# A change to a kernel

A Trainium2 kernel in raw Bass. Each change is traced through the code before it is run; then its result is given, and at the end why.

## The inputs

From the reference program:

~~~python
D_MODEL = 1024
BATCH = 1
SEQ = 256
DEPTH = 2
HEAD_DIM = 64
N_MIX_HEADS = 12
SWA_KV_HEADS = 3
SWA_WINDOW = 128
DIL_GROUPS = ((128, 1), (512, 4), (2048, 16))
DIL_HEADS = 4
MAX_DIL = 16
N_MEM = 256
MEM_HEADS = 4
BLOCK = 128
N_BUCKETS = 32
MAX_DISTANCE = 2048
D_FF = 3584
N_EXPERTS = 8
TOP_K = 2
EPS = 1e-5
NEG = -1e30
SWA_IN = N_MIX_HEADS * HEAD_DIM + 2 * SWA_KV_HEADS * HEAD_DIM + MEM_HEADS * HEAD_DIM
DIL_IN = len(DIL_GROUPS) * 3 * DIL_HEADS * HEAD_DIM + MEM_HEADS * HEAD_DIM
SWA_CAT = N_MIX_HEADS * HEAD_DIM + MEM_HEADS * HEAD_DIM
DIL_CAT = DIL_HEADS * HEAD_DIM + MEM_HEADS * HEAD_DIM
kernel_name = "hybrid_swa_sink_dilated_moe_trunk"
_drawn_inputs = setup_inputs
def setup_inputs(seed: int = 0) -> dict:
    key = jax.random.key(seed)
    ks = iter(jax.random.split(key, 32))
    f32 = jnp.float32
    n_even, n_odd = (DEPTH + 1) // 2, DEPTH // 2
    def nrm(shape, scale):
        return jax.random.normal(next(ks), shape, f32) * scale
    def gain(shape):
        return 1.0 + nrm(shape, 0.02)
    d = D_MODEL
    return {
        "x": nrm((BATCH, SEQ, d), 1.0),
        "mem": nrm((BATCH, N_MEM, d), 1.0),
        "rel_bias_table": nrm((N_BUCKETS, N_MIX_HEADS), 0.2),
        "mem_norm": gain((d,)),
        "norm_mix": gain((DEPTH, d)),
        "norm_ffn": gain((DEPTH, d)),
        "final_norm": gain((d,)),
        "swa_w_in": nrm((n_even, d, SWA_IN), d ** -0.5),
        "swa_sinks": nrm((n_even, N_MIX_HEADS), 0.5),
        "swa_w_mem_kv": nrm((n_even, d, 2 * MEM_HEADS * HEAD_DIM), d ** -0.5),
        "swa_w_out": nrm((n_even, SWA_CAT, d), SWA_CAT ** -0.5),
        "dil_w_in": nrm((n_odd, d, DIL_IN), d ** -0.5),
        "dil_w_mem_kv": nrm((n_odd, d, 2 * MEM_HEADS * HEAD_DIM), d ** -0.5),
        "dil_w_out": nrm((n_odd, DIL_CAT, d), DIL_CAT ** -0.5),
        "ffn_gate": nrm((n_even, d, D_FF), d ** -0.5),
        "ffn_up": nrm((n_even, d, D_FF), d ** -0.5),
        "ffn_down": nrm((n_even, D_FF, d), D_FF ** -0.5),
        "router": nrm((n_odd, d, N_EXPERTS), d ** -0.5),
        "moe_gate": nrm((n_odd, N_EXPERTS, d, D_FF), d ** -0.5),
        "moe_up": nrm((n_odd, N_EXPERTS, d, D_FF), d ** -0.5),
        "moe_down": nrm((n_odd, N_EXPERTS, D_FF, d), D_FF ** -0.5),
    }
def setup_inputs(seed=0):
    import zlib
    import numpy as np
    out = dict(_drawn_inputs(seed))
    spreads = {}
    factors = {'mem_norm': 6.672,
     'norm_mix': 5.164,
     'final_norm': 7.513,
     'swa_sinks': 6.37,
     'norm_ffn': 3.579}
    for name, (base, spread) in spreads.items():
        noise = np.random.default_rng([zlib.crc32(name.encode()), seed]).standard_normal(out[name].shape)
        drawn = base * np.exp(spread * noise) if base else spread * noise
        out[name] = __import__('jax').numpy.asarray(drawn.astype(out[name].dtype))
    for name, factor in factors.items():
        out[name] = (out[name] * factor).astype(out[name].dtype)
    return out
~~~

## The kernel

This version passes the check below. Parts that the changes do not touch are left out, as marked.

~~~python
from contextlib import ExitStack
import numpy as np
import concourse.bass as bass
from concourse import mybir
F32 = mybir.dt.float32
F32R = mybir.dt.float32r
I32 = mybir.dt.int32
ACT = mybir.ActivationFunctionType
ALU = mybir.AluOpType
AX = mybir.AxisListType
P = 128
D = 1024
# ... lines 13 to 16 left out
FCH = 512
STEPS = DFF // FCH
FT = FCH // P
# ... lines 20 to 33 left out
HALF = P // 2
# ... lines 35 to 44 left out
FFN_UNITS = STEPS * 6
PAIR_UNITS = 2 * FFN_UNITS
ROUNDS = PAIR_UNITS // RAW
def plan_units():
    first, n, ffn = [], 0, None
    for name, _, rows, _ in CHUNKS:
        if name == "di" and ffn is None:
            ffn, n = n, n + FFN_UNITS
        first.append(n)
        n += rows // 4
    return first, ffn, n
FIRST, FFN0, MOE0 = plan_units()
# ... lines 57 to 69 left out
def shape_constants():
# ... lines 71 to 84 left out
    c[:, 5 * P + 97:5 * P + 105] = [P, HALF] * PAIRS
# ... lines 86 to 109 left out
def wait(eng, sem, value):
    if not isinstance(value, int) or value > 0:
        eng.wait_ge(sem, value)
def free(ap, *dims):
    return bass.AP(ap.tensor, ap.offset, [list(ap.ap[0])] + [list(d) for d in dims])
def trunk(nc, x, mem, rel_bias_table, mem_norm, norm_mix, norm_ffn, final_norm, swa_w_in, swa_sinks,
# ... lines 116 to 127 left out
    with ctx:
        def sb(name, shape, dt=F32, scope=ctx):
            return scope.enter_context(nc.sbuf_tensor(name, shape, dt))
        def sem(name):
            return ctx.enter_context(nc.semaphore(name))
# ... lines 133 to 150 left out
        ident, anti, before, ones, iota1 = (mats[:, i * P:(i + 1) * P] for i in range(5))
# ... lines 152 to 163 left out
        with ExitStack() as glu:
            thi = sb("thi", [P, FT, SEQ], F32R, scope=glu)
            tlo = sb("tlo", [P, FT, SEQ], F32R, scope=glu)
# ... lines 167 to 174 left out
            small_h = sb("small_h", [P, 2, FT * HALF], scope=glu)
            put = sb("put", [P, 2, SEQ], F32R, scope=glu)
            gate = sb("gate", [P, 2], scope=glu)
            both_halves = sb("both_halves", [P, HALF], scope=glu)
# ... lines 179 to 191 left out
        ps = ctx.enter_context(nc.psum_tensor("ps", [P, 8, 512], F32))
        x_in, ident_in, const_in, out_done = sem("x_in"), sem("ident_in"), sem("const_in"), sem("out_done")
        first_in, first_hi, first_lo = sem("first_in"), sem("first_hi"), sem("first_lo")
        mem_in = [sem("mem_in0"), sem("mem_in1")]
        onehot_in, table_in, sink_in, rw_in = sem("onehot_in"), sem("table_in"), sem("sink_in"), sem("rw_in")
        gain_in, x_gain_in = [sem("gain_in0"), sem("gain_in1")], sem("x_gain_in")
        mem_gain_in, mem_gain_turned, mem_gain_ready = (
            sem("mem_gain_in"), sem("mem_gain_turned"), sem("mem_gain_ready"))
        eps_set, warm_set = sem("eps_set"), sem("warm_set")
        raw_full = [sem(f"raw_full{i}") for i in range(RAW)]
        hi_ready, lo_ready, units_done = sem("hi_ready"), sem("lo_ready"), sem("units_done")
        table_one, rows_mm, rows_sb, rows_out, bias_in = (
            sem("table_one"), sem("rows_mm"), sem("rows_sb"), sem("rows_out"), sem("bias_in"))
        sq_done, std_done, rstd_done, hn_done = sem("sq_done"), sem("std_done"), sem("rstd_done"), sem("hn_done")
        tr_done, xhi_ready, xlo_ready = sem("tr_done"), sem("xhi_ready"), sem("xlo_ready")
        chunk_done, ev_act, ev_dve, y0_done = sem("chunk_done"), sem("ev_act"), sem("ev_dve"), sem("y0_done")
        qkT_done, qk_ready, s_done, nmr_done, nm_ready = (
            sem("qkT_done"), sem("qk_ready"), sem("s_done"), sem("nmr_done"), sem("nm_ready"))
        p_ready, pT_done, pT_ready, o_done, o_out = (
            sem("p_ready"), sem("pT_done"), sem("pT_ready"), sem("o_done"), sem("o_out"))
        fexp_in, fexp_out, cat_done = sem("fexp_in"), sem("fexp_out"), sem("cat_done")
        dve_chain = sem("dve_chain")
        g_done, silu_ready, act_ready, t_done, thi_ready, tlo_ready = (
            sem("g_done"), sem("silu_ready"), sem("act_ready"), sem("t_done"), sem("thi_ready"), sem("tlo_ready"))
        zero_set, ffn_added = sem("zero_set"), sem("ffn_added")
        xtf_ready, logit_done, top_in, top_exp, rank_in, rank_done, comb_ready, table_ready = (
            sem("xtf_ready"), sem("logit_done"), sem("top_in"), sem("top_exp"), sem("rank_in"), sem("rank_done"),
            sem("comb_ready"), sem("table_ready"))
        nhi_ready, nlo_ready = sem("nhi_ready"), sem("nlo_ready")
        pick_ready, gx_done, put_done, gxhi, gxlo, put_now = (
            sem("pick_ready"), sem("gx_done"), sem("put_done"), sem("gxhi"), sem("gxlo"), sem("put_now"))
# ... lines 223 to 228 stand in the diff
        part_sq, part_ms = sem("part_sq"), sem("part_ms")
        block = ctx.enter_context(nc.Block())
        items = [[], []]
        for i in range(NH):
            items[0].append((i * HD, 768 + i // 4 * HD, 960 + i // 4 * HD))
            base = i // 4 * 768 + i % 4 * HD
            items[1].append((base, base + 256, base + 512))
        for m in range(MH):
            items[0].append((1152 + m * HD, m * HD, 256 + m * HD))
            items[1].append((2304 + m * HD, m * HD, 256 + m * HD))
# ... lines 239 to 242 left out
        B_UA, B_GA, B_UB, B_GB = 0, 2, 1, 3
# ... lines 244 to 257 left out
            return [(t * n + i, i) for i in range(n)]
        def part(x3, half, t):
            return x3[:, 4 * half:4 * half + 4, t * P:(t + 1) * P]
        def four(bank):
            return ps[:, bank, :].rearrange("p (k t) -> p k t", k=4)
        def turned(parity):
            half = slice(parity * P, (parity + 1) * P)
            return thi[:, :, half], tlo[:, :, half]
        def turned_last(t):
            tile = slice(t * P, (t + 1) * P)
# ... lines 268 to 275 stand in the diff
            return (act_h, silu)[part][:, 1, :].rearrange("p (k t) -> p k t", k=FT)
        def pair_unit(pair, i):
            return MOE0 + PAIR_UNITS * pair + i + 1
        def two(bank):
            return ps[:, bank, :].rearrange("p (k t) -> p k t", k=2)
        K2 = SWA_IN
        def keys_twice(t):
            dst = free(proj[:, t, K2:K2 + 1], (2 * HD, 3), (HD, 2), (1, HD))
            col = 768 - CHUNKS[C_SI + 1][3]
            return dst, free(ps[:, 4 + 2 * ((C_SI + 1) % 2) + t, col:col + 1], (HD, 3), (0, 2), (1, HD))
# ... lines 286 to 291 left out
        def _(sp):
# ... lines 293 to 333 left out
            def load_steps(pair, a, b):
# ... lines 335 to 342 left out
                load_two(MOE0 + PAIR_UNITS - 4, r, moe_out, a + 2 * STEPS - 2)
                load_two(MOE0 + PAIR_UNITS - 2, r, moe_out, b + 2 * STEPS - 2)
# ... lines 345 to 397 left out
        def _(act):
# ... lines 399 to 402 left out
            def cut(c, rounds):
                act.wait_ge(raw_full[c % RAW], 16 * uses(c, rounds))
                wait(act, units_done, c + RAW * rounds - HIS + 1)
                act.activation(whi[:, c % HIS, 0:span(c)], raw[:, c % RAW, 0:span(c)], ACT.Copy).then_inc(hi_ready, 1)
            def cut_upto(n):
                while nxt[0] < n:
                    cut(nxt[0], 0)
                    nxt[0] += 1
            def preload(func):
                column = 48 + preloads[0]
                preloads[0] += 1
                act.activation(stats[:, column:column + 1], ident[:, 0:1], func)
# ... lines 415 to 426 left out
            def xT_hi(op, t):
# ... lines 428 to 433 left out
                for b, half in token_banks(op, t):
                    act.wait_ge(tr_done, TR0[op] + b + 1)
                    act.activation(part(xhi, half, t), four(b), ACT.Copy).then_inc(xhi_ready, 1)
            def mem_hi(half):
                for t in range(TILES):
                    b = 2 * t + half
                    act.wait_ge(tr_done, TR0[T_MEM] + b + 1)
                    for j in range(4):
                        kt = 4 * half + j
                        last = act.activation(xhi[:, kt, t * P:(t + 1) * P], ps[:, b, j * P:(j + 1) * P], ACT.Copy,
                                              scale=mem_gain[:, kt:kt + 1])
                    last.then_inc(xhi_ready, 1)
            def chunk_out(c, dst):
# ... lines 447 to 450 left out
                if c == C_SI + 1:
                    act.activation(*keys_twice(0), ACT.Copy, scale=rstd[:, 2 * k:2 * k + 1])
                act.activation(dst, ps[:, chunk_bank(c, 0), 0:CHUNKS[c][1]], ACT.Copy, scale=rstd[:, 2 * k:2 * k + 1])\
                    .then_inc(ev_act, 1)
            def attention(layer):
                base = ITEMS * layer
                for n in range(ITEMS + 1):
                    if n < ITEMS and n % 2 == 0:
# ... lines 459 to 461 left out
                        act.activation(qk[:, pair % 2, :], ps[:, 0, :], ACT.Copy).then_inc(qk_ready, 1)
                    if n >= 1:
                        i = n - 1
                        bank = score_bank(i)
# ... lines 466 to 469 left out
                        for qb, (a, b) in enumerate([(0, w0), (w0, w0 + SEQ)]):
                            scores = probs[:, i % 3, a:b] if i < NH else ps[:, bank, a:b]
# ... lines 472 to 478 left out
            def glu_silu(t, ev, signal, value, scale=1.0):
                act.wait_ge(signal, value)
                act.activation(silu[:, t, :], ps[:, B_G[t], :], ACT.Silu, scale=scale).then_inc(silu_ready, 1)
            def glu_thi(t, ev, unit, dst):
                act.wait_ge(t_done, ev + 1)
                wait(act, units_done, unit)
                act.activation(dst, ps[:, B_G[t], :].rearrange("p (k t) -> p k t", k=FT), ACT.Copy)\
# ... lines 486 to 489 left out
            act.activation(mem_gain, ps[:, 4, 0:KT], ACT.Copy).then_inc(mem_gain_ready, 1)
            act.wait_ge(mem_gain_ready, 1)
            mem_hi(0)
            for j in range(4):
# ... lines 494 to 497 left out
                act.activation(whi[:, 0, j * 512:(j + 1) * 512], raw[:, 0, j * 512:(j + 1) * 512], ACT.Copy)\
# ... lines 499 to 514 left out
            for layer in range(2):
                act.wait_ge(rows_mm, layer + 1)
                act.activation(rows[:, layer, :], ps[0:NH, 4 + layer, 0:RLEN], ACT.Copy, scale=8.0).then_inc(rows_sb, 1)
# ... lines 518 to 535 left out
            preload(ACT.Silu)
            for i in range(4):
                cut(FFN0 + 2 + i, 0)
# ... lines 539 to 543 left out
            def dense_step(s, odd, last=False):
                for i in range(4):
                    cut(FFN0 + 6 * odd + i, s - odd)
                glu_silu(0, s * TILES, g_done, s + 1, rstd[:, 4:5])
                glu_silu(1, s * TILES + 1, units_done, s * 6 + FFN0 + 2, rstd[:, 5:6])
                for i in range(2):
                    cut(FFN0 + 6 * odd + 4 + i, s - odd)
# ... lines 551 to 580 left out
            def route_turned(t):
                for b, half in token_banks(T_ROUTE, t):
                    act.wait_ge(tr_done, TR0[T_ROUTE] + b + 1)
                    act.activation(part(xtf, half, t), four(b), ACT.Copy).then_inc(xtf_ready, 1)
            def n_hi(t):
                act.wait_ge(hn_done, normed(4, t))
                act.activation(nhi[:, t, :], hn[:, t, :], ACT.Copy).then_inc(nhi_ready, 1)
# ... lines 588 to 598 left out
            preload(ACT.Silu)
            def gather_hi(pair):
                for b in range(4):
                    act.wait_ge(gx_done, 4 * pair + b + 1)
                    act.activation(xhi[:, 2 * b:2 * b + 2, 0:P + HALF], two(B_X[b])[:, :, 0:P + HALF], ACT.Copy)\
                        .then_inc(gxhi, 1)
            def put_out(pair):
                act.wait_ge(put_done, pair + 1)
                act.activation(put[:, :, :].rearrange("p o t -> p (o t)"), ps[:, B_PUT, :], ACT.Copy).then_inc(put_now, 1)
                act.activation(gate[:, :], ps[:, B_GATE, 0:2], ACT.Copy).then_inc(put_now, 1)
            def y_hi(odd, b):
                dst = (yhi, yhi_b)[odd]
                act.activation(dst[:, b * 512:(b + 1) * 512], ps[:, B_Y[odd][b], :], ACT.Copy, scale=gate[:, odd:odd + 1])\
                    .then_inc(yhi_ready, 1)
            def large_silu(pair, s, unit):
                act.wait_ge(units_done, unit)
                act.activation(silu[:, 0, :], ps[:, B_GA, :], ACT.Silu).then_inc(silu_a, 1)
            def large_thi(pair, s):
                act.wait_ge(turned_a, STEPS * pair + s + 1)
                act.activation(thi[:, :, 0:P], ps[:, B_GA, :].rearrange("p (k t) -> p k t", k=FT), ACT.Copy)\
                    .then_inc(thi_a, 1)
# ... lines 620 to 628 stand in the diff
            def experts(pair, first=False, final=False):
                r = ROUNDS * pair
                if not first:
                    act.wait_ge(units_done, pair_unit(pair - 1, PAIR_UNITS - 3))
                    for b in range(2):
                        y_hi(0, b)
                    cut(MOE0 + 1, r)
                    cut(MOE0 + 2, r)
                    act.wait_ge(units_done, pair_unit(pair - 1, PAIR_UNITS - 1))
                    for b in range(2):
                        y_hi(1, b)
                for i in range(3, 7):
                    cut(MOE0 + i, r)
                large_silu(pair, 0, pair_unit(pair, 3))
                for i in range(7, 9):
                    cut(MOE0 + i, r)
                large_thi(pair, 0)
                sums_of(0, pair_unit(pair, 5))
                put_out(pair)
                cut(MOE0 + 9, r)
                sums_of(1, pair_unit(pair, 7))
# ... lines 650 to 655 stand in the diff
                        cut(c + i, rs)
                    small_thi(pair, s - 1)
                    for i in range(5, 7):
                        cut(c + i, rs)
                    sums_of(0, unit + 3)
                    for i in range(7, 9):
                        cut(c + i, rs)
                    large_silu(pair, s, unit + 5)
                    for i in range(9, 11):
                        cut(c + i, rs)
                    sums_of(1, unit + 7)
                    for i in range(11, 13):
# ... lines 668 to 673 stand in the diff
                small_thi(pair, STEPS - 1)
                if not final:
                    cut(MOE0 + PAIR_UNITS, r)
                    gather_hi(pair + 1)
            gather_hi(0)
            experts(0, first=True)
            act.wait_ge(pairs_ready, 1)
            middle = act.value_load(jobs_i[0:1, 0:1], min_val=PAIRS - 2, max_val=2 * PAIRS - 2)
            with act.Fori(0, middle) as k:
                experts(k + 1)
            experts(middle + 1, final=True)
            preload(ACT.Sqrt)
            act.wait_ge(units_done, pair_unit(middle + 1, PAIR_UNITS - 3))
# ... lines 687 to 690 left out
            act.wait_ge(units_done, pair_unit(middle + 1, PAIR_UNITS - 1))
# ... lines 692 to 704 left out
        def _(dve):
# ... lines 706 to 711 left out
            def cut(c, rounds):
                dve.wait_ge(hi_ready, c + RAW * rounds + 1)
                wait(dve, units_done, c + RAW * rounds - LOS + 1)
                n = span(c)
                dve.tensor_tensor(wlo[:, c % LOS, 0:n], raw[:, c % RAW, 0:n], whi[:, c % HIS, 0:n].bitcast(F32),
                                  ALU.subtract).then_inc(lo_ready, 1)
            def cut_upto(n):
                while nxt[0] < n:
                    cut(nxt[0], 0)
# ... lines 721 to 726 left out
            def gained(k, t, src, signal, value):
                dve.wait_ge(signal, value)
                wait_gain(k)
                dve.tensor_tensor(hn[:, t, :], src[:, t, :], gain[:, k % 2, :], ALU.mult).then_inc(hn_done, 1)
# ... lines 731 to 733 left out
            def norm(k, t, src):
# ... lines 735 to 737 left out
                dve.scalar_tensor_tensor(hn[:, t, :], src[:, t, :], rstd[:, 2 * k + t:2 * k + t + 1],
                                         gain[:, k % 2, :], ALU.mult, ALU.mult).then_inc(hn_done, 1)
            def xT_lo(op, t):
                for b, half in token_banks(op, t):
                    dve.wait_ge(xhi_ready, TR0[op] + b + 1)
                    dve.tensor_tensor(part(xlo, half, t), four(b), part(xhi, half, t).bitcast(F32), ALU.subtract)\
                        .then_inc(xlo_ready, 1)
            def mem_lo(half):
                dve.wait_ge(mem_gain_ready, 1)
                for t in range(TILES):
                    b = 2 * t + half
                    dve.wait_ge(xhi_ready, TILES * half + t + 1)
                    for j in range(4):
                        kt = 4 * half + j
                        cols = slice(t * P, (t + 1) * P)
                        last = dve.scalar_tensor_tensor(xlo[:, kt, cols], ps[:, b, j * P:(j + 1) * P],
                                                        mem_gain[:, kt:kt + 1], xhi[:, kt, cols].bitcast(F32),
                                                        ALU.mult, ALU.subtract)
                    last.then_inc(xlo_ready, 1)
            def chunk_out(c, dst):
# ... lines 758 to 762 left out
                if c == C_SI + 1:
                    dve.tensor_scalar(*keys_twice(1), own, None, ALU.mult)
                dve.tensor_scalar(dst, ps[:, chunk_bank(c, 1), 0:CHUNKS[c][1]], own, None, ALU.mult).then_inc(ev_dve, 1)
            def chunk_add(c, t):
# ... lines 767 to 771 left out
                dve.tensor_tensor(h[:, t, cols], h[:, t, cols], ps[:, chunk_bank(c, t), :], ALU.add)\
# ... lines 773 to 776 left out
            def attention(layer, factors, weights):
                base = ITEMS * layer
                for n in range(1, ITEMS + 3):
                    i = n - 1
                    if i < ITEMS:
                        dve.wait_ge(s_done, base + i + 1)
                        bank = score_bank(i)
# ... lines 784 to 788 left out
                        for qb, (a, b) in enumerate([(0, w0), (w0, w0 + SEQ)]):
                            most = sm[:, 16 * qb + i:16 * qb + i + 1]
                            if i < NH:
                                last = dve.tensor_tensor_reduce(probs[:, i % 3, a:b], ps[:, bank, a:b],
                                                                bias[:, i, SEQ - (b - a):SEQ], 1.0, LOWEST,
                                                                ALU.add, ALU.max, most)
                            else:
                                last = dve.tensor_reduce(most, ps[:, bank, a:b], AX.X, ALU.max)
                            last.then_inc(nmr_done, 1)
                        dve.wait_ge(nmr_done, 2 * (base + i + 1))
                        dve.tensor_scalar(free(sm[:, 32 + i:33 + i], (16, 2)), free(sm[:, i:i + 1], (16, 2)), -0.125,
                                          None, ALU.mult).then_inc(nm_ready, 1)
# ... lines 801 to 815 left out
            def memory_out(layer, t, dst):
                dve.wait_ge(o_done, 4 * (4 * layer + 4))
                dve.tensor_tensor(dst.rearrange("p (i d) -> p i d", i=MH),
                                  ps[:, 7, t * SEQ:(t + 1) * SEQ].rearrange("p (i d) -> p i d", i=MH),
                                  free(sm[:, 108 + 16 * t:109 + 16 * t], (1, MH), (0, HD)), ALU.mult)\
                    .then_inc(cat_done, 1)
            def factors0():
# ... lines 823 to 827 left out
                link(dve.tensor_scalar(sm[:, 256:268], sm[:, 496:508], -1.0, None, ALU.mult))
# ... lines 829 to 831 left out
            def weights0():
# ... lines 833 to 836 left out
                link(dve.tensor_tensor(tmp, f, den[:, :, 0:NH], ALU.mult))
                link(dve.tensor_tensor(tmp, tmp, es, ALU.add))
                link(dve.reciprocal(tmp, tmp))
                link(dve.tensor_tensor(wts[:, :, 0:NH], f, tmp, ALU.mult))
# ... lines 841 to 848 left out
            def weights1():
# ... lines 850 to 853 left out
                link(dve.tensor_tensor(sm[:, 200:224].rearrange("p (q i) -> p q i", q=2),
                                       sm[:, 128:152].rearrange("p (q i) -> p q i", q=2), den[:, :, 0:NH], ALU.mult))
                link(dve.tensor_tensor(tot, tmp[:, :, 0, :], tmp[:, :, 1, :], ALU.add))
                link(dve.tensor_tensor(tot, tot, tmp[:, :, 2, :], ALU.add))
                link(dve.reciprocal(tot, tot))
                for g in range(3):
                    last = dve.tensor_tensor(wts[:, :, 4 * g:4 * g + 4], f[:, :, g, :], tot, ALU.mult)
                link(last)
            def glu_scaled(t, ev):
                dve.wait_ge(silu_ready, ev + 1)
                dve.scalar_tensor_tensor(act_h[:, t, :], ps[:, B_U[t], :], rstd[:, 4 + t:5 + t], silu[:, t, :], ALU.mult,
                                         ALU.mult).then_inc(act_ready, 1)
            def glu_mul(t, ev):
                dve.wait_ge(silu_ready, ev + 1)
                dve.tensor_tensor(act_h[:, t, :], ps[:, B_U[t], :], silu[:, t, :], ALU.mult).then_inc(act_ready, 1)
            def glu_tlo(t, ev, both):
                hi, lo = both
                dve.wait_ge(thi_ready, ev + 1)
                dve.tensor_tensor(lo, ps[:, B_G[t], :].rearrange("p (k t) -> p k t", k=FT), hi.bitcast(F32),
# ... lines 873 to 903 left out
            for t in range(TILES):
                dve.tensor_tensor(hn[:, t, 0:NH * HD].rearrange("p (i d) -> p i d", i=NH), oraw[:, t, 0:NH, :],
                                  free(sm[:, 96 + 16 * t:97 + 16 * t], (1, NH), (0, HD)), ALU.mult)
# ... lines 907 to 923 left out
            for i in range(4):
                cut(FFN0 + 2 + i, 0)
# ... lines 926 to 930 left out
            def dense_step(s, odd, last=False):
                for i in range(4):
                    cut(FFN0 + 6 * odd + i, s - odd)
                for t in range(TILES):
                    glu_scaled(t, s * TILES + t)
                for i in range(2):
                    cut(FFN0 + 6 * odd + 4 + i, s - odd)
# ... lines 938 to 946 left out
            def ffn_add(t):
# ... lines 948 to 951 left out
                for b in range(2):
                    dve.tensor_tensor(h[:, t, b * 512:(b + 1) * 512], h[:, t, b * 512:(b + 1) * 512],
                                      ps[:, B_Y[t][b], :], ALU.add).then_inc(ffn_added, 1)
# ... lines 955 to 966 left out
            for t in range(TILES):
                link(dve.tensor_tensor(oraw[:, t, 0:NH, :], oraw[:, t, 0:NH, :],
                                       free(sm[:, 96 + 16 * t:97 + 16 * t], (1, NH), (0, HD)), ALU.mult))
                o = oraw[:, t, :, :].rearrange("p i d -> p (i d)")
                link(dve.tensor_tensor(hn[:, t, 0:256], o[:, 0:256], o[:, 256:512], ALU.add))
                dve.tensor_tensor(hn[:, t, 0:256], hn[:, t, 0:256], o[:, 512:NH * HD], ALU.add)
# ... lines 973 to 983 left out
            dve.tensor_tensor(both_halves[:, :], ident[:, 0:HALF], ident[:, HALF:P], ALU.add).then_inc(halves_set, 1)
# ... lines 985 to 1002 left out
            link(dve.tensor_tensor(eq.rearrange("p (t c) -> p t c", t=2), eq.rearrange("p (t c) -> p t c", t=2),
                                   free(tri[:, 0:1], (0, 2), (1, 64)), ALU.mult))
            link(dve.tensor_tensor(gt, gt, eq, ALU.add))
            dve.tensor_reduce(top, l3, AX.X, ALU.max)
            link(dve.tensor_reduce(rank, gt.rearrange("p (t f) -> p t f", f=NE), AX.X, ALU.add))
# ... lines 1008 to 1020 left out
            link(dve.scalar_tensor_tensor(rt[:, 368:384], ps[:, B_RANK, 0:16], 1.0, sel, ALU.add, ALU.mult))
            dve.wait_ge(rank_done, 2)
            dve.tensor_copy(counts, ps[:, B_RANK + 2, 0:NE])
            link(dve.tensor_tensor(ordered, ps[:, B_RANK + 2, 0:NE], tie_break, ALU.add))
            link(dve.tensor_tensor(less.rearrange("p (e f) -> p e f", f=NE), free(ordered[:, 0:1], (0, NE), (1, NE)),
                                   free(ordered[:, 0:1], (1, NE), (0, NE)), ALU.is_lt))
            link(dve.tensor_reduce(count_rank, less.rearrange("p (e f) -> p e f", f=NE), AX.X, ALU.add))
            link(dve.tensor_tensor(one3, free(count_rank[:, 0:1], (0, NE), (1, NE)),
                                   free(job_rank[:, 0:1], (1, NE), (0, NE)), ALU.is_equal))
            link(dve.tensor_tensor(place, twice, free(rt[:, 368:369], (NE, 2), (0, NE), (1, NE)), ALU.mult))
            link(dve.tensor_reduce(pos[:, :, 0:NE], place, AX.X, ALU.add))
            def make_pick(t, col):
                dve.tensor_scalar(pick[:, t, 0, :], iota1, pos[:, t, col(0)], None, ALU.is_equal).then_inc(pick_ready, 1)
                dve.tensor_scalar(pick[:, t, 1, :].rearrange("p (r s) -> p r s", r=2), free(iota1[:, 0:1], (0, 2), (1, HALF)),
# ... lines 1035 to 1037 left out
            def expert_numbers():
                link(dve.tensor_tensor(number, one3, free(expert_no[:, 0:1], (0, NE), (1, NE)), ALU.mult))
                link(dve.tensor_reduce(rt[:, 528:536], number, AX.X, ALU.add))
                dve.tensor_copy(jobs_i[0:1, 2:2 + NE], rt[0:1, 528:536])
                dve.tensor_copy(jobs_i[0:1, 2 + NE:2 + 2 * NE], rt[0:1, 528:536]).then_inc(table_ready, 1)
            def combine_gates():
                dve.wait_ge(top_exp, 1)
                link(dve.tensor_tensor(ex, ex, sel.rearrange("p (t e) -> p t e", t=2), ALU.mult))
                link(dve.tensor_reduce(tot, ex, AX.X, ALU.add))
                link(dve.reciprocal(tot, tot))
                link(dve.tensor_tensor(all_gates.rearrange("p (t e) -> p t e", t=2), ex, free(tot, (1, 2), (0, NE)), ALU.mult))
                link(dve.tensor_tensor(gates, twice, free(all_gates[:, 0:1], (NE, 2), (0, NE), (1, NE)), ALU.mult))
                link(dve.tensor_reduce(comb[:, :, 0:NE], gates, AX.X, ALU.add))
                dve.tensor_copy(comb[:, :, NE:COLS], comb[:, :, 0:NE]).then_inc(comb_ready, 1)
            def rest_of_jobs():
                load_of_job, over, last_over = rt[:, 536:544], rt[:, 544:552], rt[:, 552:560]
                dve.tensor_tensor(pos[:, :, NE:COLS], pos[:, :, 0:NE], free(room[:, 0:1], (0, 2), (1, NE)), ALU.subtract)
                link(dve.tensor_tensor(load_of, one3, free(counts[:, 0:1], (0, NE), (1, NE)), ALU.mult))
                link(dve.tensor_reduce(load_of_job, load_of, AX.X, ALU.add))
                link(dve.tensor_tensor(over, load_of_job, room, ALU.is_gt))
                link(dve.tensor_tensor(last_over, over, pair_no, ALU.mult))
                link(dve.tensor_reduce(rt[:, 560:561], last_over, AX.X, ALU.max))
                dve.tensor_scalar(rt[:, 561:562], rt[:, 560:561], PAIRS - 2.0, None, ALU.add)
                link(dve.tensor_scalar(rt[:, 562:563], rt[:, 560:561], float(PAIRS), None, ALU.add))
# ... lines 1062 to 1066 left out
            def gather_lo(pair):
                for b in range(4):
                    dve.wait_ge(gxhi, 4 * pair + b + 1)
                    k = slice(2 * b, 2 * b + 2)
                    dve.tensor_tensor(xlo[:, k, 0:P], two(B_X[b])[:, :, 0:P], xhi[:, k, 0:P].bitcast(F32), ALU.subtract)
                    dve.tensor_tensor(xhi[:, k, P + HALF:2 * P], two(B_X[b])[:, :, P + HALF:2 * P],
                                      xhi[:, k, P:P + HALF].bitcast(F32), ALU.subtract).then_inc(gxlo, 1)
            def y_lo(pair, odd):
                hi, lo = ((yhi, ylo), (yhi_b, ylo_b))[odd]
                for b in range(2):
                    dve.wait_ge(yhi_ready, 4 * pair + 2 * odd + 1 + b)
                    dve.scalar_tensor_tensor(lo[:, b * 512:(b + 1) * 512], ps[:, B_Y[odd][b], :], gate[:, odd:odd + 1],
                                             hi[:, b * 512:(b + 1) * 512].bitcast(F32), ALU.mult, ALU.subtract)\
                        .then_inc(ylo_ready, 1)
            def add_scattered(pair):
                for n in range(4):
                    dve.wait_ge(sc_done, 4 * pair + 1 + n)
                    t, b = n // 2, n % 2
                    dve.tensor_tensor(h[:, t, b * 512:(b + 1) * 512], h[:, t, b * 512:(b + 1) * 512],
                                      ps[:, B_SC[n], :], ALU.add).then_inc(h_added, 1)
            def large_mul(pair, s):
                dve.wait_ge(silu_a, STEPS * pair + s + 1)
                dve.tensor_tensor(act_h[:, 0, :], ps[:, B_UA, :], silu[:, 0, :], ALU.mult).then_inc(act_a, 1)
            def large_tlo(pair, s):
# ... lines 1091 to 1099 stand in the diff
                dve.tensor_tensor(small_t(1), small_act(), small_t(0).bitcast(F32), ALU.subtract).then_inc(tlo_b, 1)
            def experts(pair, first=False, final=False):
                r = ROUNDS * pair
                if not first:
                    y_lo(pair - 1, 0)
                    cut(MOE0 + 1, r)
                    cut(MOE0 + 2, r)
                    y_lo(pair - 1, 1)
                for i in range(3, 6):
                    cut(MOE0 + i, r)
                large_mul(pair, 0)
                if not first:
                    add_scattered(pair - 1)
                for i in range(6, 8):
                    cut(MOE0 + i, r)
                if first:
                    rest_of_jobs()
                with dve.Fori(1, STEPS) as s:
# ... lines 1118 to 1125 stand in the diff
                    small_tlo(pair, s - 1)
                    for i in range(5, 9):
                        cut(c + i, rs)
                    large_mul(pair, s)
                    for i in range(9, 12):
                        cut(c + i, rs)
                if not final:
# ... lines 1133 to 1140 stand in the diff
                if not final:
                    cut(MOE0 + PAIR_UNITS, r)
                    gather_lo(pair + 1)
            expert_numbers()
            cut_upto(MOE0 + 2)
            gather_lo(0)
            cut_upto(MOE0 + 3)
            combine_gates()
            experts(0, first=True)
            dve.wait_ge(pairs_ready, 1)
# ... lines 1151 to 1156 left out
            def add_half(b, t):
                cols = slice(b * 512, (b + 1) * 512)
                dve.wait_ge(sc_done, 4 * middle + 4 + 2 * b + t + 1)
                dve.tensor_tensor(h[:, t, cols], h[:, t, cols], ps[:, B_SC_LAST[2 * t + b], :], ALU.add).then_inc(h_added, 1)
# ... lines 1161 to 1163 left out
            for t in range(TILES):
                dve.wait_ge(part_sq, t + 1)
                dve.tensor_scalar(part_mean[:, t:t + 1], part_sum[:, t:t + 1], 1.0 / D, EPS, ALU.mult, ALU.add)\
# ... lines 1167 to 1170 left out
        def _(pe):
# ... lines 1172 to 1175 left out
            def keep_warm(bank, n):
                for _ in range(n):
                    pe.matmul(ps[:, bank, 0:SEQ], ident, mats[:, 0:SEQ], start=True, stop=True)
            def transpose_x(op, t):
                turned = op in (T_CAT0, T_CAT1)
                for b, half in token_banks(op, t):
                    for j in range(4):
                        kt = 4 * half + j
                        rows_ = memx if op == T_MEM else hn
                        dst, src = ps[:, b, j * P:(j + 1) * P], rows_[:, t, kt * P:(kt + 1) * P]
                        if turned:
                            last = pe.matmul(dst, src, anti, start=True, stop=True)
                        else:
                            last = pe.transpose(dst, src, ident)
# ... lines 1190 to 1193 left out
            def chunk(c, op=None, between=None, by_tile=False, at=0, by_unit=False):
# ... lines 1195 to 1203 left out
                for step, (i, t) in enumerate(order):
# ... lines 1205 to 1212 left out
                    for j in range(4):
                        kt = 4 * i + j
# ... lines 1215 to 1219 left out
                        last = three(dst, xhi[:, kt, t * P:(t + 1) * P], xlo[:, kt, t * P:(t + 1) * P],
                                     whi[:, u % HIS, cols], wlo[:, u % LOS, cols], kt == 0, kt == 4 * n_units - 1)
# ... lines 1222 to 1227 left out
            def attention(layer):
                base = ITEMS * layer
                for n in range(ITEMS + 4):
                    if n < ITEMS and n % 2 == 0:
# ... lines 1232 to 1236 left out
                        for t in range(TILES):
# ... lines 1238 to 1241 left out
                            last = pe.transpose(ps[:, 0, SEQ + t * P:SEQ + (t + 1) * P], keys, ident)
# ... lines 1243 to 1266 left out
                    if 0 <= i < ITEMS:
                        pe.wait_ge(p_ready, 2 * (base + i + 1))
                        wait(pe, pT_ready, base + i - 1)
                        for j in range(3 if i < NH else 4):
                            last = pe.transpose(ps[:, 1 + (base + i) % 2, j * P:(j + 1) * P],
                                                probs[:, i % 3, j * P:(j + 1) * P], ident)
# ... lines 1273 to 1288 left out
            def in_tile(c, rounds, t, bank, half):
                for j in range(4):
                    kt = 4 * half + j
                    cols = slice(j * FCH, (j + 1) * FCH)
                    rows_ = slice(t * P, (t + 1) * P)
                    last = three(ps[:, bank[t], :], xhi[:, kt, rows_], xlo[:, kt, rows_],
                                 whi[:, c % HIS, cols], wlo[:, c % LOS, cols], kt == 0, kt == KT - 1)
                return last
            def unit_in(c, rounds, tiles, bank, half, first_tile_done=None):
                pe.wait_ge(lo_ready, c + RAW * rounds + 1)
                for t in range(tiles):
                    last = in_tile(c, rounds, t, bank, half)
# ... lines 1301 to 1317 left out
            def hidden_t(t, ev):
                pe.wait_ge(act_ready, ev + 1)
                for j in range(FT):
                    last = pe.transpose(ps[:, B_G[t], j * P:(j + 1) * P], act_h[:, t, j * P:(j + 1) * P], ident)
# ... lines 1322 to 1337 left out
            pe.transpose(ps[:, 4, 0:KT], gain_rows[:, :], ident[0:KT, 0:KT]).then_inc(mem_gain_turned, 1)
# ... lines 1339 to 1420 left out
            for t in range(TILES):
                for c in (C_DO, C_DO + 1):
# ... lines 1423 to 1425 left out
                    for kt in range(4):
                        cols = slice(kt * 512, (kt + 1) * 512)
                        last = three(ps[:, chunk_bank(c, t), :], xhi[:, kt, t * P:(t + 1) * P],
                                     xlo[:, kt, t * P:(t + 1) * P], whi[:, u % HIS, cols], wlo[:, u % LOS, cols],
                                     kt == 0, kt == 3)
# ... lines 1431 to 1434 left out
            for t in range(TILES):
# ... lines 1436 to 1439 left out
                for kt in range(KT):
                    if kt % 4 == 0:
                        pe.wait_ge(xtf_ready, 2 * t + kt // 4 + 1)
                    last = pe.matmul(ps[:, B_LG[t], 0:NE], xtf[:, kt, t * P:(t + 1) * P], rw[:, kt, :],
                                     start=kt == 0, stop=kt == KT - 1)
# ... lines 1445 to 1448 left out
            pe.matmul(ps[:, B_RANK, 0:NE], before, sel[0], start=True, stop=True)
            pe.matmul(ps[:, B_RANK, NE:2 * NE], ones, sel[0], start=True, stop=False)
            pe.matmul(ps[:, B_RANK, NE:2 * NE], before, sel[1], start=False, stop=True).then_inc(rank_done, 1)
            pe.matmul(ps[:, B_RANK + 2, 0:NE], ones, sel[0], start=True, stop=False)
            pe.matmul(ps[:, B_RANK + 2, 0:NE], ones, sel[1], start=False, stop=True).then_inc(rank_done, 1)
            def gather(pair, first=False):
                pe.wait_ge(pick_ready, 4 * pair + 4)
                for kt in range(KT):
                    dst = ps[:, B_X[kt // 2], kt % 2 * SEQ:(kt % 2 + 1) * SEQ]
                    for n, (t, part) in enumerate([(t, part) for t in range(TILES) for part in (nhi, nlo)]):
                        last = pe.matmul(dst, part[:, t, kt * P:(kt + 1) * P], pick[:, t, :, :], start=n == 0, stop=n == 3)
                    if kt % 2 == 1:
                        last.then_inc(gx_done, 1)
                    if kt == KT - 3 and not first:
                        pe.wait_ge(act_b, STEPS * pair)
            def put_turned(pair):
                for odd in range(2):
                    for t in range(TILES):
                        pe.transpose(ps[:, B_PUT, odd * SEQ + t * P:odd * SEQ + (t + 1) * P],
                                     pick[:, t, odd, :].bitcast(F32), ident)
                pe.wait_ge(comb_ready, 1)
                for odd in range(2):
                    for t in range(TILES):
                        last = pe.matmul(ps[:, B_GATE, odd:odd + 1], pick[:, t, odd, :].bitcast(F32),
                                         comb[:, t, bass.ds(2 * pair + odd, 1)], start=t == 0, stop=t == 1)
                last.then_inc(put_done, 1)
            def place(odd, lo, b, bank, start, stop):
                src = ((yhi, ylo), (yhi_b, ylo_b))[odd][lo]
                for t in range(TILES):
                    last = pe.matmul(ps[:, bank[2 * t + b], :], put[:, odd, t * P:(t + 1) * P],
# ... lines 1479 to 1502 left out
            def small_in(c, rounds, bank, half):
                pe.wait_ge(lo_ready, c + RAW * rounds + 1)
                for j in range(4):
                    kt = 4 * half + j
                    cols = slice(j * FCH, (j + 1) * FCH)
                    both, own = xhi[:, kt, P:2 * P], xhi[:, kt, P:P + HALF]
                    hi, lo = whi[:, c % HIS, cols], wlo[:, c % LOS, cols]
                    if kt < KT - 1:
                        pe.matmul(ps[:, bank, :], both, hi, start=kt == 0, stop=False)
                        last = pe.matmul(ps[0:HALF, bank, :], own, lo, start=False, stop=False)
                    else:
                        pe.matmul(ps[0:HALF, bank, :], own, lo, start=False, stop=False)
                        last = pe.matmul(ps[:, bank, :], both, hi, start=False, stop=True)
                last.then_inc(units_done, 1)
            def small_products(c, half, j, b, stop):
                ft = 2 * half + j
                cols = slice(j * D + b * 512, j * D + b * 512 + 512)
                pe.matmul(ps[0:HALF, B_Y[1][b], :], thi[:, ft, P:P + HALF], wlo[:, c % LOS, cols], start=False, stop=False)
# ... lines 1521 to 1525 left out
                        last = small_products(c, half, j, b, final and half == 1 and j == 1)
                last.then_inc(units_done, 1)
            def small_out_by_halves(c, rounds):
                for b in range(2):
                    for i in range(2):
                        pe.wait_ge(lo_ready, c + i + RAW * rounds + 1)
                        for j in range(2):
                            last = small_products(c + i, i, j, b, i == 1 and j == 1)
                        if b == 1:
                            last.then_inc(units_done, 1)
# ... lines 1536 to 1546 stand in the diff
                for j in range(FT):
                    last = pe.transpose(ps[:, B_GA, j * P:(j + 1) * P], act_h[:, 0, j * P:(j + 1) * P], ident)
                last.then_inc(turned_a, 1)
            def large_out(c, rounds, half, final=False):
                unit_out(c, rounds, [(thi[:, :, 0:P], tlo[:, :, 0:P])], half, final)
            def experts(pair, first=False, final=False):
                r = ROUNDS * pair
                for i in range(2):
                    pe.wait_ge(gxlo, 4 * pair + 2 * i + 2)
                    unit_in(MOE0 + i, r, 1, (B_UA,), i)
                for i in range(2):
                    unit_in(MOE0 + 2 + i, r, 1, (B_GA,), i)
                if not first:
                    scatter(pair - 1)
                for i in range(2):
                    small_in(MOE0 + 4 + i, r, B_UB, i)
                large_t(pair, 0)
                if not first:
                    pe.wait_ge(h_added, 4 * pair)
                put_turned(pair)
                for i in range(2):
                    small_in(MOE0 + 6 + i, r, B_GB, i)
                pe.wait_ge(put_now, 2 * pair + 2)
                clear_y(TILES)
                fold(pair, 0)
                with pe.Fori(1, STEPS) as s:
# ... lines 1573 to 1578 stand in the diff
                    for i in range(2):
                        unit_in(c + 4 + i, rs, 1, (B_GA,), i)
                    pe.wait_ge(act_b, STEPS * pair + s)
                    for i in range(2):
                        small_in(c + 6 + i, rs, B_GB, i)
                    for i in range(2):
                        large_out(c + 8 + i, rs, i)
                    large_t(pair, s)
                    pe.wait_ge(tlo_b, STEPS * pair + s)
                    for i in range(2):
                        small_out(c + 10 + i, rs, i)
                    fold(pair, s)
                pe.wait_ge(tlo_a, STEPS * pair + STEPS)
                for i in range(2):
                    large_out(MOE0 + PAIR_UNITS - 4 + i, r, i, True)
# ... lines 1594 to 1596 left out
                if final:
                    small_out_by_halves(MOE0 + PAIR_UNITS - 2, r)
                else:
                    for i in range(2):
                        small_out(MOE0 + PAIR_UNITS - 2 + i, r, i, True)
# ... lines 1602 to 1605 left out
            gather(0, first=True)
            keep_warm(6, 1)
            experts(0, first=True)
# ... lines 1609 to 1635 left out
~~~

## The check

Each version is built for the chip and then run in the instruction-level simulator with its race detector on. The run must end, and the outputs must be finite and agree with the reference within bounds. A version can fail by a data race, a semaphore race, a deadlock, NaN or inf, wrong values, a read of memory that it has not written, or a refusal by the build. The simulator fills memory that was never written with NaN and refuses most reads of bytes that still belong to an earlier tile.

## Change 1, to the kernel above

~~~diff
--- before.py
+++ after.py
@@ -223,6 +223,8 @@
         silu_a, act_a, turned_a, thi_a, tlo_a = (
             sem("silu_a"), sem("act_a"), sem("turned_a"), sem("thi_a"), sem("tlo_a"))
         halves_set, sums_out, folded = sem("halves_set"), sem("sums_out"), sem("folded")
+        up_turned, up_added, gate_added = sem("up_turned"), sem("up_added"), sem("gate_added")
+        up_copied, gate_copied = sem("up_copied"), sem("gate_copied")
         silu_b, act_b, thi_b, tlo_b = sem("silu_b"), sem("act_b"), sem("thi_b"), sem("tlo_b")
         pairs_ready, y_half = sem("pairs_ready"), sem("y_half")
         yhi_ready, ylo_ready, sc_done, h_added = sem("yhi_ready"), sem("ylo_ready"), sem("sc_done"), sem("h_added")
@@ -268,8 +270,10 @@
             return tuple(a[:, :].rearrange("p (k t) -> p k t", k=FT)[:, :, tile] for a in (yhi, ylo))
         def small_t(part):
             return thi[:, :, P + HALF * part:P + HALF * (part + 1)]
-        def small_folded(part):
-            return ps[:, B_GB, (1 - part) * FT * HALF:(2 - part) * FT * HALF]
+        def turned_half(bank, half):
+            return ps[:, bank, :].rearrange("p (k t) -> p k t", k=FT)[:, :, half * HALF:(half + 1) * HALF]
+        def turned_both(bank):
+            return ps[:, bank, :].rearrange("p (k two t) -> p k t two", k=FT, two=2)
         def small_act():
             return small_h[:, 1, :].rearrange("p (k t) -> p k t", k=FT)
         def small_sums(part):
@@ -620,9 +624,15 @@
             def sums_of(part, unit):
                 act.wait_ge(units_done, unit)
                 act.activation(small_sums(part), four((B_UB, B_GB)[part]), ACT.Copy).then_inc(sums_out, 1)
+            def second_halves(pair, s):
+                act.wait_ge(folded, STEPS * pair + s + 1)
+                act.activation(small_h[:, 0, :].rearrange("p (k t) -> p k t", k=FT), turned_half(B_GB, 1), ACT.Copy)\
+                    .then_inc(gate_copied, 1)
+                act.wait_ge(up_turned, STEPS * pair + s + 1)
+                act.activation(small_act(), turned_half(B_UB, 1), ACT.Copy).then_inc(up_copied, 1)
             def small_silu(pair, s):
-                act.wait_ge(folded, STEPS * pair + s + 1)
-                act.activation(small_h[:, 0, :], small_folded(1), ACT.Silu).then_inc(silu_b, 1)
+                act.wait_ge(gate_added, STEPS * pair + s + 1)
+                act.activation(small_h[:, 0, :], small_h[:, 0, :], ACT.Silu).then_inc(silu_b, 1)
             def small_thi(pair, s):
                 act.wait_ge(act_b, STEPS * pair + s + 1)
                 act.activation(small_t(0), small_act(), ACT.Copy).then_inc(thi_b, 1)
@@ -650,6 +660,7 @@
                 with act.Fori(1, STEPS) as s:
                     c, rs = MOE0 - 4, r + 2 * s
                     unit = pair_unit(pair, 12 * s - 4)
+                    second_halves(pair, s - 1)
                     cut(c + 2, rs)
                     small_silu(pair, s - 1)
                     for i in range(3, 5):
@@ -668,6 +679,7 @@
                         cut(c + i, rs)
                     large_thi(pair, s)
                     cut(c + 13, rs)
+                second_halves(pair, STEPS - 1)
                 cut(MOE0 + PAIR_UNITS - 2, r)
                 small_silu(pair, STEPS - 1)
                 cut(MOE0 + PAIR_UNITS - 1, r)
@@ -1091,9 +1103,17 @@
                 dve.wait_ge(thi_a, STEPS * pair + s + 1)
                 dve.tensor_tensor(tlo[:, :, 0:P], ps[:, B_GA, :].rearrange("p (k t) -> p k t", k=FT),
                                   thi[:, :, 0:P].bitcast(F32), ALU.subtract).then_inc(tlo_a, 1)
+            def small_up(pair, s):
+                dve.wait_ge(up_copied, STEPS * pair + s + 1)
+                dve.tensor_tensor(small_act(), turned_half(B_UB, 0), small_act(), ALU.add).then_inc(up_added, 1)
+            def small_gate(pair, s):
+                dve.wait_ge(gate_copied, STEPS * pair + s + 1)
+                dve.tensor_tensor(small_h[:, 0, :].rearrange("p (k t) -> p k t", k=FT), turned_half(B_GB, 0),
+                                  small_h[:, 0, :].rearrange("p (k t) -> p k t", k=FT), ALU.add).then_inc(gate_added, 1)
             def small_mul(pair, s):
                 dve.wait_ge(silu_b, STEPS * pair + s + 1)
-                dve.tensor_tensor(small_h[:, 1, :], small_folded(0), small_h[:, 0, :], ALU.mult)\
+                dve.wait_ge(up_added, STEPS * pair + s + 1)
+                dve.tensor_tensor(small_h[:, 1, :], small_h[:, 1, :], small_h[:, 0, :], ALU.mult)\
                     .then_inc(act_b, 1)
             def small_tlo(pair, s):
                 dve.wait_ge(thi_b, STEPS * pair + s + 1)
@@ -1118,8 +1138,10 @@
                     c, rs = MOE0 - 4, r + 2 * s
                     cut(c, rs)
                     large_tlo(pair, s - 1)
-                    for i in range(1, 3):
-                        cut(c + i, rs)
+                    cut(c + 1, rs)
+                    small_gate(pair, s - 1)
+                    small_up(pair, s - 1)
+                    cut(c + 2, rs)
                     small_mul(pair, s - 1)
                     for i in range(3, 5):
                         cut(c + i, rs)
@@ -1133,8 +1155,10 @@
                     build_pick(pair + 1)
                 cut(MOE0 + PAIR_UNITS - 4, r)
                 large_tlo(pair, STEPS - 1)
-                for i in range(1, 3):
-                    cut(MOE0 + PAIR_UNITS - 4 + i, r)
+                cut(MOE0 + PAIR_UNITS - 3, r)
+                small_gate(pair, STEPS - 1)
+                small_up(pair, STEPS - 1)
+                cut(MOE0 + PAIR_UNITS - 2, r)
                 small_mul(pair, STEPS - 1)
                 cut(MOE0 + PAIR_UNITS - 1, r)
                 small_tlo(pair, STEPS - 1)
@@ -1536,11 +1560,13 @@
                     if b == 0:
                         last.then_inc(y_half, 1)
             def fold(pair, s):
+                pe.wait_ge(sums_out, 2 * (STEPS * pair + s) + 1)
+                for j in range(FT):
+                    last = pe.transpose(ps[:, B_UB, j * P:(j + 1) * P], small_sums(0)[:, j, :], ident)
+                last.then_inc(up_turned, 1)
                 pe.wait_ge(sums_out, 2 * (STEPS * pair + s) + 2)
-                for part in range(2):
-                    for j in range(FT):
-                        last = pe.matmul(small_folded(part)[:, j * HALF:(j + 1) * HALF], small_sums(part)[:, j, :],
-                                         both_halves[:, :], start=True, stop=True)
+                for j in range(FT):
+                    last = pe.transpose(ps[:, B_GB, j * P:(j + 1) * P], small_sums(1)[:, j, :], ident)
                 last.then_inc(folded, 1)
             def large_t(pair, s):
                 pe.wait_ge(act_a, STEPS * pair + s + 1)
@@ -1573,6 +1599,7 @@
                     c, rs = MOE0 - 4, r + 2 * s
                     for i in range(2):
                         unit_in(c + i, rs, 1, (B_UA,), i)
+                    pe.wait_ge(up_added, STEPS * pair + s)
                     for i in range(2):
                         small_in(c + 2 + i, rs, B_UB, i)
                     pe.wait_ge(tlo_a, STEPS * pair + s)
~~~

### Trace

1. Hunks in order.
- Semaphores: `up_turned`, `up_added`, `gate_added`, `up_copied`, `gate_copied` are added.
- Helpers: `small_folded` (both parts in `B_GB`) goes. `turned_half(bank, half)` takes 64 of each 128 columns. `turned_both` is added and has no printed caller.
- ACT: `second_halves` copies half 1 of `B_GB` to `small_h[:, 0]` and half 1 of `B_UB` to `small_h[:, 1]`. `small_silu` now works in SBUF, in place.
- ACT calls: `second_halves(pair, s - 1)` at the loop top, and `second_halves(pair, STEPS - 1)` after the loop.
- DVE: `small_up` and `small_gate` add half 0 from PSUM; `small_mul` reads SBUF only and waits on `up_added`. They are called after `cut(c + 1, rs)`, and after `cut(MOE0 + PAIR_UNITS - 3, r)` in the tail.
- PE: `fold` transposes part 0 into bank `B_UB` and part 1 into `B_GB`.
- PE loop: `pe.wait_ge(up_added, STEPS * pair + s)` precedes `small_in(c + 2 + i, rs, B_UB, i)`.

2. Values and shapes. `small_sums(0)[:, j, :]` is [128, 128]. Its transpose puts features on partitions and the 128 rows in columns j*128 to j*128+127. Rows 0-63 hold hi·hi plus hi·lo and rows 64-127 hold lo·hi, as `small_in` shows. Half 0 plus half 1 is therefore the sum that `both_halves` formed. Four transposes fill 512 fp32 columns, one bank. `turned_half` is [128, 4, 64], the same shape as `small_act()`. The arithmetic agrees.

3. Operand rules. `small_up` and `small_gate` each have one PSUM input and one SBUF input. The Trainium skill's PSUM page allows a VectorE instruction at most one PSUM tensor input, so both are legal. ACT reads PSUM and writes fp32 SBUF. PE reads SBUF and writes PSUM. `act_h` is already transposed by `hidden_t`. The declaration of `silu` is left out, but the old matmul took it beside an F32 operand.

4. Can `small_silu` or `small_mul` meet half-made data? The chain for step 0 of pair 0: `folded` reaches 1; ACT copies gate, `gate_copied` 1; `up_turned` 1, ACT copies up, `up_copied` 1. DVE adds gate, `gate_added` 1; adds up, `up_added` 1. ACT silu waits `gate_added` 1. `small_mul` waits `silu_b` 1 and `up_added` 1, which also covers the VectorE read after write. For any s the values are `STEPS * pair + s + 1`, one increment per step from one producer. No other increment can meet these waits.

5. Reuse of `small_h`. `second_halves(s)` overwrites slot 0, last read by `small_mul(s-1)`, and slot 1, last read by `small_tlo(s-1)`. Before `fold(pair, s)` PE has waited `act_b` at `STEPS * pair + s` and `tlo_b` at `STEPS * pair + s`. Then `folded` and `up_turned` release ACT. Both old reads are ordered inside the loop.

6. Bank conflicts inside a step. ACT reads bank 3 half 1, and DVE reads bank 3 half 0 only after `gate_copied`. The same holds on bank 1 with `up_copied`. ACT on bank 1 beside DVE on bank 3 touches different banks. `fold` writes bank 1 after `sums_out` 2n+1, when ACT has finished copying bank 1, and bank 3 after 2n+2. These are ordered.

7. Does anything wait in a circle? Loop trip s=1: PE has run `fold(pair, 0)`, so ACT's `second_halves(pair, 0)` passes. DVE does `cut(c)`, `large_tlo`, `cut(c + 1)`; the whi for c+1 came from the previous trip's `cut(c + 13, rs)`. PE's `unit_in(c + 0..1)` needs only those two. DVE then adds gate and up, `up_added` is reached, and PE goes on to `small_in(c + 2)`, whose cuts follow on ACT and DVE. A middle trip repeats this. In the tail `fold(pair, STEPS - 1)` ends PE's loop before `second_halves(pair, STEPS - 1)` needs it. No cycle appears.

8. Bank 1 between steps. In trip s, `small_in(c + 2 + i, rs, B_UB, i)` starts after `up_added` reaches `STEPS * pair + s`, meaning `small_up(pair, s-1)` has finished. That closes bank 1 inside the loop. The last step of a pair has no following trip, so who writes bank 1 next?

9. For a pair that is not final, the next writer to examine is `gather(pair + 1)`. It writes `ps[:, B_X[kt // 2], ...]`, and its only printed guard for the folded data is `if kt == KT - 3 and not first: pe.wait_ge(act_b, STEPS * pair)`. KT is 8, so the wait stands after kt = 5: `B_X[0]`, `B_X[1]` and `B_X[2]` are written before it, and only `B_X[3]` after it.

10. Which banks are these? The `B_X` line and the call site (probably lines 1594 to 1596) are left out. The printed lines constrain them. A wait on `act_b` inside `gather` would be idle after `small_out`, whose `thi` comes from that very `small_mul`; so `gather` is placed before the last `small_out`, beside the last `large_out`. At that time `B_Y[0]` still awaits `y_hi`, and `B_Y[1]` is still accumulating, which takes four banks. The four `B_X` banks must then be 0 to 3. The single late bank matches the old layout, in which all folded data lay in `B_GB`.

11. The new layout has folded data in banks 1 and 3. One guarded bank cannot cover both. With bank 3 in the last place, bank 1 is written at some kt of 0 to 5, before the wait. Is it ordered by something else? PE before it waits `tlo_a` at `STEPS * pair + STEPS`, and `lo_ready` for units PAIR_UNITS-4 and -3. On DVE, `large_tlo(pair, STEPS - 1)` and `cut(MOE0 + PAIR_UNITS - 3, r)` both come before `small_gate` and `small_up`. `pick_ready` comes from `build_pick(pair + 1)`, earlier still. None of these implies `up_copied` or `up_added` for step STEPS-1.

12. So for pair 0 going to pair 1, gather's matmuls write bank 1 while ACT's copy of `turned_half(B_UB, 1)` and DVE's read of `turned_half(B_UB, 0)` have no order with them. Bytes overlap, and the two engines also share a bank and quadrants, which the PSUM page names as a collision. In the old code bank 1 was free once `sums_out` was seen by `fold`.

13. Correction to scope in step 8: the first `small_in` of the next pair is safe, since gather's late `act_b` wait precedes it. The final pair runs no further gather, so the defect sits between pairs. The unread `both_halves` and the unused `turned_both` do no harm, and five semaphores are a small addition.

14. Weighing: arithmetic, operands and waits within a step are sound. The one fault is gather's write to `B_UB` without `up_added`, first met at the end of pair 0. The race detector needs only missing order, so any damaged values would come second. Remaining doubt lies in the hidden `B_X` and the hidden call site. The forecast is a data race.

Verdict before the run: it fails with a data race (chance of passing: 12 in 100).

### Result

The version failed with a data race.

~~~text
PsumBankConflict: PSUM bank conflict (core 0): PE WRITE(ps) and the earlier Activation READ(ps) both use PSUM bank 1, partitions 0-31, and nothing orders them: the earlier instruction is Activation instruction #409 and engine PE is only synchronized with Activation instructions through #407.
Prior Instruction I-1411 : ACT Activation wait:S[up_turned]>=7 out=[dt.float32@small_h_set+256:[[512, 128], [1, 256]]] in=[dt.float32@ps_set+576:[[4096, 128], [128, 4], [1, 64]], 0, 1, 0] func=ActivationFunctionType.Copy  update:S[up_copied]++1
Current Instruction I-5961 :  PE Matmult out=[dt.float32@ps_set+512:[[4096, 128], [1, 256]]] in=[dt.float32r@pick_set:[[512, 128], [1, 256]], dt.float32r@nhi_set+256:[[2048, 128], [1, 128]]] start_tensor_calc=True stop_tensor_calc=False tile_size=(128, 128) tile_position=(0, 0) 
~~~

## Trying a fix

Steps 9 to 12 found it. `up_turned` >= 7 is `second_halves(0, 6)`; the matmul at ps+512 with `nhi`+256 is `gather(1)` at kt = 2, bank 1. A repair must order `up_added` at `STEPS * pair` before kt = 2, leaving the other folded bank's later wait alone.

~~~diff
--- before.py
+++ after.py
@@ -1484,4 +1484,6 @@
                     if kt % 2 == 1:
                         last.then_inc(gx_done, 1)
+                    if kt == 1 and not first:
+                        pe.wait_ge(up_added, STEPS * pair)
                     if kt == KT - 3 and not first:
                         pe.wait_ge(act_b, STEPS * pair)
~~~

`up_added` follows `up_copied`, so one wait orders both the ACT copy and the DVE read before bank 1 is written. The later `act_b` wait already needs that `small_up`, which needs nothing from `gather`, so no new circle should arise. The count matches one increment per step. Bank 3 keeps its guard. The remaining doubt is a hidden fault in later pairs, or in the final scatter, whose lines are left out. Chance of passing: 88 in 100.

The patched version passed the check.

The run confirms that the wait before kt = 2 removes the conflict without a deadlock; the patched version was not run on a chip. It cures the fault by ordering both bank 1 readers, and keeps all of the change. It gives up the overlap of kt 2 to 5 with `small_up`. A wait before all of `gather` would also do, but would hold back kt 0 and 1.

## Why change 1 failed

A PE write to a PSUM bank must be ordered after every earlier read by another engine in the same bank and quadrant. Before the change, `fold`'s wait on `sums_out` had already freed bank 1. The rule comes from the message, and the PSUM page supports it: a PE write and an ACT read in one bank and quadrant at the same time raise an error, and the read mostly gets wrong data. The bytes overlap too, so a chip whose timing brings the two together would be harmed (not run).

The trace in hindsight. The forecast was right. Steps 9 to 12 decided it: kt 0 to 5 lie before the `act_b` wait, and nothing earlier implies `up_copied`.

Step 7 is false in one detail. For trip s=1 it says the whi "came from the previous trip's `cut(c + 13, rs)`", but no trip precedes it. PAIR_UNITS is 84, and 12 units advance 2 rounds, so RAW is 6; the unit is MOE0 + 9, cut by `cut(MOE0 + 9, r)` before the loop. The conclusion stands.

Step 10 rested on the left-out `B_X` and call site. The message settles `B_X[1]` as bank 1, but not the other three. The sentence "Bank 3 keeps its guard" in the try rests on the same left-out line. The DVE read in step 12 is a likely second conflict that the message does not name; the patched version's wait covers it.

To carry over. When a change moves intermediate data into another PSUM bank, list every later writer of that bank, across the loop's end and into the next pair, and check that each is ordered after the new readers, by its own wait or by an earlier one. A guard placed for the old bank may stand too late for the new one.
